# A change to a kernel

A Trainium2 kernel in raw Bass. Each change is traced through the code before it is run; then its result is given, and at the end why.

## The inputs

From the reference program:

~~~python
D_MODEL = 1024
BATCH = 1
SEQ = 256
DEPTH = 1
CHUNK = 64
Q_BLOCK = 128
EPS = 1e-6
D_ATTN = D_MODEL // 2
HEAD_DIM = 64
N_HEADS = D_ATTN // HEAD_DIM
N_IDX_HEADS = 4
IDX_DIM = 64
TOPK_MAX = 256
D_POOL = D_MODEL // 2
POOL_WINDOWS = (2, 4, 8, 16)
N_POOL_GROUPS = len(POOL_WINDOWS)
POOL_GROUP_DIM = D_POOL // N_POOL_GROUPS
N_BRANCH = 2
N_EXPERTS = 32
TOP_K_EXPERTS = 4
D_EXPERT = D_MODEL
SWIGLU_LIMIT = 7.0
SWIGLU_ALPHA = 1.702
_WIDTHS = (D_ATTN, D_ATTN, D_ATTN, N_IDX_HEADS * IDX_DIM, IDX_DIM, N_IDX_HEADS, D_POOL, N_BRANCH * D_MODEL)
D_IN_PROJ = sum(_WIDTHS)
SPLIT_OFFSETS = tuple(int(v) for v in np.cumsum(_WIDTHS)[:-1])
kernel_name = "hybrid_dsa_pool_moe_block"
_drawn_inputs = setup_inputs
def setup_inputs(seed: int = 0) -> dict:
    key = jax.random.key(seed)
    ks = jax.random.split(key, 20)
    f32 = jnp.float32
    nrm = lambda k, shape, s: jax.random.normal(k, shape, f32) * s
    return {
        "x": nrm(ks[0], (BATCH, SEQ, D_MODEL), 1.0),
        "attn_norm_g": 1.0 + nrm(ks[1], (DEPTH, D_MODEL), 0.05),
        "w_in": nrm(ks[2], (DEPTH, D_MODEL, D_IN_PROJ), D_MODEL ** -0.5),
        "q_norm_g": 1.0 + nrm(ks[3], (DEPTH, HEAD_DIM), 0.05),
        "k_norm_g": 1.0 + nrm(ks[4], (DEPTH, HEAD_DIM), 0.05),
        "pool_w": nrm(ks[5], (DEPTH, N_POOL_GROUPS, POOL_GROUP_DIM, POOL_GROUP_DIM), POOL_GROUP_DIM ** -0.5),
        "pool_b": nrm(ks[6], (DEPTH, D_POOL), 0.02),
        "pool_scale": 1.0 + nrm(ks[7], (DEPTH, D_POOL), 0.05),
        "w_branch_attn": nrm(ks[8], (DEPTH, D_ATTN, D_MODEL), D_ATTN ** -0.5),
        "w_branch_pool": nrm(ks[9], (DEPTH, D_POOL, D_MODEL), D_POOL ** -0.5),
        "w_out": nrm(ks[10], (DEPTH, D_MODEL, D_MODEL), D_MODEL ** -0.5),
        "ffn_norm_g": 1.0 + nrm(ks[11], (DEPTH, D_MODEL), 0.05),
        "router_w": nrm(ks[12], (DEPTH, D_MODEL, N_EXPERTS), D_MODEL ** -0.5),
        "router_b": nrm(ks[13], (DEPTH, N_EXPERTS), 0.01),
        "expert_w1": nrm(ks[14], (DEPTH, N_EXPERTS, D_MODEL, 2 * D_EXPERT), D_MODEL ** -0.5),
        "expert_b1": nrm(ks[15], (DEPTH, N_EXPERTS, 2 * D_EXPERT), 0.02),
        "expert_w2": nrm(ks[16], (DEPTH, N_EXPERTS, D_EXPERT, D_MODEL), D_EXPERT ** -0.5),
        "expert_b2": nrm(ks[17], (DEPTH, N_EXPERTS, D_MODEL), 0.02),
    }
def setup_inputs(seed=0):
    import zlib
    import numpy as np
    out = dict(_drawn_inputs(seed))
    spreads = {}
    factors = {'q_norm_g': 4.13, 'k_norm_g': 3.072, 'expert_b1': 5.503, 'expert_b2': 6.362}
    for name, (base, spread) in spreads.items():
        noise = np.random.default_rng([zlib.crc32(name.encode()), seed]).standard_normal(out[name].shape)
        drawn = base * np.exp(spread * noise) if base else spread * noise
        out[name] = __import__('jax').numpy.asarray(drawn.astype(out[name].dtype))
    for name, factor in factors.items():
        out[name] = (out[name] * factor).astype(out[name].dtype)
    return out
~~~

## The kernel

This version passes the check below. Parts that the changes do not touch are left out, as marked.

~~~python
from contextlib import ExitStack
import concourse.bass as bass
from concourse import mybir
F32 = mybir.dt.float32
I32 = mybir.dt.int32
U32 = mybir.dt.uint32
ALU = mybir.AluOpType
ACT = mybir.ActivationFunctionType
AX_X = mybir.AxisListType.X
P = 128
BANK = 512
EPS = 1e-6
# ... lines 13 to 17 left out
TOP_EXPERTS = 4
# ... lines 19 to 21 left out
SLOTS = 64
FIRST_SLOTS = 64
def block_kernel(nc, x, attn_norm_g, w_in, q_norm_g, k_norm_g, pool_w, pool_b, pool_scale,
                 w_branch_attn, w_branch_pool, w_out, ffn_norm_g, router_w, router_b,
                 expert_w1, expert_b1, expert_w2, expert_b2, out):
    _, T, D = x.shape
    HD = q_norm_g.shape[1]
    DA = w_branch_attn.shape[1]
    H = DA // HD
    G = len(POOL_WINDOWS)
    E = router_w.shape[2]
    FE = expert_w2.shape[2]
    IH, ID = 4, 64
    TT = T // P
    KD = D // P
    KA = DA // P
    TOPK = min(TOPK_MAX, T // 4)
    KEYS = [P * (tt + 1) for tt in range(TT)]
    KEY_AT = [0, KEYS[0]]
    KEYS_ALL = sum(KEYS)
    COL_IQ = 3 * DA
    COL_IK = COL_IQ + IH * ID
    COL_IW = COL_IK + ID
    COL_U = COL_IW + IH
    COL_G = COL_U + DA
    W_IDX = COL_U - COL_IQ
# ... lines 48 to 50 left out
    B_WA, B_WP, B_WO = B_G0 + 4, B_G0 + 5, B_G0 + 6
# ... lines 52 to 57 left out
    with ExitStack() as ctx:
        def sb(name, shape, dt=F32):
            return ctx.enter_context(nc.sbuf_tensor(name, shape, dt))
        def sem(name):
            return ctx.enter_context(nc.semaphore(name))
        ring = sb("ring", [P, RING, 2048])
        S0 = SLOT_W1[1]
        def scratch(slot, at, size):
            flat = ring[:, :, :].rearrange("p s n -> p (s n)")
            base = (S0 + slot) * 2048 + at
            return flat[:, base:base + size]
        hT = scratch(0, 0, KD * T).rearrange("p (k t) -> p k t", k=KD)
# ... lines 70 to 72 left out
        attnT = scratch(1, 1024, KA * T).rearrange("p (k t) -> p k t", k=KA)
        qT = scratch(2, 0, KA * T).rearrange("p (k t) -> p k t", k=KA)
        kT = scratch(2, 1024, KA * T).rearrange("p (k t) -> p k t", k=KA)
# ... lines 76 to 78 left out
        mergedT = scratch(5, 0, KD * T).rearrange("p (k t) -> p k t", k=KD)
        probsT = scratch(6, 1024, H * KEYS_ALL)
        iqT = scratch(6, 1024, 2 * T).rearrange("p (b t) -> p b t", b=2)
        ikT = scratch(6, 1536, T)
        relu = scratch(6, 1792, IH * KEYS_ALL).rearrange("p (h n) -> p h n", h=IH)
# ... lines 84 to 101 stand in the diff
        ones = sb("ones", [P, P])
        before = sb("before", [P, P])
        slot_id = sb("slot_id", [P, 2 * SLOTS])
        expert_id = sb("expert_id", [P, TOP_EXPERTS * E])
        slot_fb = expert_id
        rw = sb("rw", [P, KD, E])
        rb = sb("rb", [P, E])
        unselected = work[:, 3, 0:KEYS_ALL]
        vec_rows = sb("vec_rows", [26, P])
        vecs = sb("vecs", [P, 26])
        V_G1, V_G2, V_PB, V_PS, V_QK = 0, 8, 16, 20, 24
        pool_wsb = sb("pool_wsb", [P, G, P])
# ... lines 114 to 124 left out
        rt8 = sb("rt8", [P, TT, 8])
        ri8 = sb("ri8", [P, TT, 8], U32)
        rid = sb("rid", [P, TT, 8])
        rexp = sb("rexp", [P, TT, 8])
        rsum = sb("rsum", [P, TT, 4])
# ... lines 130 to 136 stand in the diff
        bank = [ctx.enter_context(nc.psum_tensor(f"bank{i}", [P, BANK], F32)) for i in range(8)]
        acc = bank[0:4]
        ps_gate, ps_lin, ps_out, ps_gather = bank[4:8]
        x_in = [sem(f"x_in{i}") for i in range(TT)]
        small_in = sem("small_in")
        block_in = [sem(f"block_in{i}") for i in range(N_BLOCKS)]
        b2_in = sem("b2_in")
# ... lines 144 to 165 stand in the diff
                self.eng, self.step, self.n = eng, step, 0
            def link(self, ins):
                self.n += 1
                ins.then_inc(self.step, 1)
                self.eng.wait_ge(self.step, self.n)
# ... lines 171 to 173 left out
        def block_w(i, width, rows=KD):
            return at_block(i)[:, 0:rows * width].rearrange("p (k n) -> p k n", k=rows)
        def heads(ap):
            return ap.rearrange("p (h d) -> p h d", h=H)
        def logit_ps(tt, h):
            if tt == 0:
                return bank[2 + h % 2][:, (h // 2) * P:(h // 2 + 1) * P]
            return bank[(4 if h % 2 == 0 else 0) + h // 4][:, (h // 2 % 2) * T:(h // 2 % 2 + 1) * T]
# ... lines 182 to 185 left out
        PROB_AT = {u: BANK * j + P * i for j, job in enumerate(PROB_JOBS) for i, u in enumerate(job)}
        GATE_BANK = [2, 3, 4, 5]
        def w1_slot(parity, c):
            return ring[:, SLOT_W1[parity] + c, :]
        def w2_slot(c):
            return ring[:, SLOT_W2 + c, :]
        def w1_dram(e, c):
            return expert_w1[0][bass.ds(e, 1), c * P:(c + 1) * P, :].rearrange("a p n -> p (a n)")
        def w2_dram(e, c):
# ... lines 195 to 219 stand in the diff
            for j in range(4):
                mm = pe.transpose(ps_gate[:, j * P:(j + 1) * P], act_e[:, j * P:(j + 1) * P], ident[:, :])
            return mm
        def down(pe, w, c):
            for k in (2 * c, 2 * c + 1):
                at = (k % 4) * P + (k // 4) * SLOTS
                for half in range(2):
                    col = (k % 2) * D + half * BANK
# ... lines 228 to 254 stand in the diff
                sp.dma_start(xs[:, tt, :], x[0, tt * P:(tt + 1) * P, :]).then_inc(x_in[tt], 16)
            def used(i):
                done, n = {B_IDX: (s["iw_ps"], 1), B_K: (s["k_ps"], TT), B_Q: (s["q_ps"], TT), B_V: (s["v_ps"], TT),
                           B_U: (s["uT_ps"], 2), B_WA: (s["branch_ps"], 2 * TT), B_WP: (s["branch_ps"], 2 * TT),
                           B_WO: (s["out_ps"], 2 * TT)}.get(i, (s["gate_ps"], TT * (i - B_G0 + 1)))
                sp.wait_ge(done, n)
            def load_block(i):
                if i == B_IDX:
                    dst, src = block_w(i, W_IDX), w_in[0][:, COL_IQ:COL_U]
                elif i < B_WA:
                    col = {B_K: DA, B_Q: 0, B_V: 2 * DA, B_U: COL_U}.get(i, COL_G + (i - B_G0) * BANK)
                    dst, src = block_w(i, BANK), w_in[0][:, col:col + BANK]
                elif i == B_WA:
                    dst, src = block_w(i, D, KA), w_branch_attn[0]
                elif i == B_WP:
                    dst, src = block_w(i, D, KA), w_branch_pool[0]
                else:
                    half = i - B_WO
                    dst, src = block_w(i, D, KD // 2), w_out[0][half * D // 2:(half + 1) * D // 2, :]
                if i >= POSITIONS:
                    used(i - POSITIONS)
                sp.dma_start(dst, src.rearrange("(k p) n -> p k n", p=P)).then_inc(block_in[i], 16)
            def load_w1(e, parity, c):
                sp.dma_start(w1_slot(parity, c), w1_dram(e, c)).then_inc(w1_in[parity][c], 16)
            def load_w2(e, c):
                sp.dma_start(w2_slot(c).rearrange("p (k n) -> p k n", k=2), w2_dram(e, c)).then_inc(w2_in[c], 16)
            for i in range(N_BLOCKS):
                load_block(i)
                if i == B_IDX:
                    sp.wait_ge(s["vec_row_ok"], 16 * 6)
# ... lines 285 to 297 left out
            sp.wait_ge(s["mergedT_ps"], 2 * TT)
# ... lines 299 to 307 left out
            def w1_of(e, parity):
                for c in range(W1_CHUNKS):
                    if c < W1_CHUNKS - 1:
                        sp.wait_ge(w1_used, e * (W1_CHUNKS - 1) + (c + 3 - 2 * W1_CHUNKS))
                    else:
                        sp.wait_ge(gemm1, e - 1)
                    load_w1(e, parity, c)
            def w2_of(e):
                for c in range(W2_CHUNKS):
                    if c < W2_CHUNKS - 1:
                        sp.wait_ge(w2_used, e * (W2_CHUNKS - 1) + (c + 2 - W2_CHUNKS))
                    else:
                        sp.wait_ge(gemm2, e)
# ... lines 321 to 331 stand in the diff
            sp.wait_ge(s["most_ok"], 1)
            most_reg = sp.value_load(most_i[0:1, 0:1], min_val=0, max_val=T)
            with sp.If(most_reg > FIRST_SLOTS):
                with sp.Fori(0, PASSES) as r:
                    with sp.Fori(0, E) as e:
                        sp.wait_ge(acc_done, (r * E + e) * (2 * TT) + 2 * TT)
                        for c in range(W1_CHUNKS):
                            sp.dma_start(w1_slot(0, c), w1_dram(e, c)).then_inc(f_w, 16)
                        for c in range(W2_CHUNKS):
                            sp.dma_start(w2_slot(c).rearrange("p (k n) -> p k n", k=2), w2_dram(e, c)).then_inc(f_w, 16)
            for j in range(2 * TT):
                tt, cols = j // 2, slice((j % 2) * BANK, (j % 2 + 1) * BANK)
                sp.wait_ge(s["result_ok"], j + 1)
                sp.dma_start(out[0, tt * P:(tt + 1) * P, cols], xs[:, tt, cols]).then_inc(s["stored"], 16)
            sp.wait_ge(s["stored"], 16 * 2 * TT)
        @block.gpsimd
        def _(pool):
            chain = Chain(pool, pool_step)
            chain.link(nc.gpsimd.memset(ident[:, :], 0.0))
            nc.gpsimd.affine_select(out=ident[:, :], in_=ident[:, :], compare_op=ALU.not_equal, fill=1.0,
                                    base=0, pattern=[[-1, P]], channel_multiplier=1).then_inc(s["ident_ok"], 1)
            chain.link(nc.gpsimd.memset(ones[:, :], 1.0))
            nc.gpsimd.affine_select(out=before[:, :], in_=ones[:, :], compare_op=ALU.is_gt, fill=0.0,
                                    base=0, pattern=[[1, P]], channel_multiplier=-1).then_inc(s["consts"], 1)
            nc.gpsimd.iota(slot_id[:, :], [[0, 2], [1, SLOTS]], base=1, channel_multiplier=0,
                           allow_small_or_imprecise_dtypes=True).then_inc(s["consts"], 1)
            nc.gpsimd.iota(expert_id[:, :], [[0, TOP_EXPERTS], [1, E]], base=0, channel_multiplier=0,
                           allow_small_or_imprecise_dtypes=True).then_inc(s["consts"], 1)
            chain.link(nc.gpsimd.iota(inv_count[:, :, :], [[0, G], [1, 16]], base=1, channel_multiplier=0,
                                      allow_small_or_imprecise_dtypes=True))
            for g, w in enumerate(POOL_WINDOWS):
                nc.gpsimd.tensor_scalar_min(inv_count[:, g, :], inv_count[:, g, :], float(w)).then_inc(s["consts"], 1)
            pool.wait_ge(s["uT_sb"], 2)
            pool.wait_ge(s["inv_ok"], 1)
            src = uT
            for j in range(G):
                dst = (sumT, diffT)[j % 2]
# ... lines 369 to 375 left out
                nc.gpsimd.tensor_tensor(diffT[:, j, :], diffT[:, j, :], uT[:, j, :], ALU.subtract).then_inc(s["diff_ok"], 1)
                src = dst
        @block.scalar
        def _(act):
# ... lines 380 to 420 left out
            for tt in range(TT):
                act.wait_ge(s["dots_ps"], tt + 1)
                for r in range(2):
                    src = bank[2 + 2 * tt + r][:, 0:2 * KEYS[tt]].rearrange("p (b n) -> p b n", b=2)
                    dst = relu[:, r:IH:2, KEY_AT[tt]:KEY_AT[tt] + KEYS[tt]]
# ... lines 426 to 459 left out
            for b in range(2):
                act.wait_ge(s["pooled_ps"], b + 1)
                for g in (2 * b, 2 * b + 1):
                    chain.link(nc.scalar.activation(pooledT[:, g, :], bank[b][:, (g % 2) * T:(g % 2 + 1) * T], ACT.Identity,
                                                    bias=vecs[:, V_PB + g:V_PB + g + 1]))
                    nc.scalar.activation(pooledT[:, g, :], pooledT[:, g, :], ACT.Copy,
                                         scale=vecs[:, V_PS + g:V_PS + g + 1]).then_inc(s["pooled_sb"], 1)
            sigmoids(3)
            for j in range(2 * TT):
                act.wait_ge(s["mergedT_ps"], j + 1)
                tt, half = j // 2, j % 2
                nc.scalar.copy(mergedT[:, 4 * half:4 * half + 4, tt * P:(tt + 1) * P],
                               bank[6 + half][:, :].rearrange("p (k t) -> p k t", k=4)).then_inc(s["mergedT_sb"], 1)
            act.wait_ge(s["attn_ps"], TT)
            act.dma_start(b2_all, expert_b2[0]).then_inc(b2_in, 16)
            for tt in range(TT):
                part = stats[:, 1, 2 * tt:2 * tt + 1]
                rms = stats[:, 1, 2 * tt + 1:2 * tt + 2]
                act.wait_ge(s["x1_ok"], 2 * tt + 1)
                chain.link(nc.scalar.activation(hTe, xs[:, tt, 0:BANK], ACT.Square, accum_out=part))
                chain.link(nc.scalar.activation(part, part, ACT.Identity, bias=eps[:, 0:1], scale=1.0 / D))
                for b in range(2 - tt):
                    act.wait_ge(s["x1T_ps"], 2 * tt + b + 1)
                    nc.scalar.copy(x1T[:, 2 * tt + b, :, :], bank[4 + 2 * tt + b][:, :].rearrange("p (k t) -> p k t", k=4)).then_inc(s["x1T_act"], 1)
                act.wait_ge(s["x1_ok"], 2 * tt + 2)
                chain.link(nc.scalar.activation(hTe, xs[:, tt, BANK:D], ACT.Square, accum_out=rms))
                nc.scalar.activation(rms, rms, ACT.Sqrt, bias=part, scale=1.0 / D).then_inc(s["x1_rms"], 1)
                if tt:
                    act.wait_ge(s["weightT_ps"], 1)
                    nc.scalar.copy(weightT[:, 0:P], ps_lin[0:E, 0:P]).then_inc(s["weightT_sb"], 1)
                act.wait_ge(s["rt_top"], tt + 1)
                nc.scalar.activation(rexp[:, tt, 0:TOP_EXPERTS], rt8[:, tt, 0:TOP_EXPERTS], ACT.Exp,
                                     bias=rsum[:, tt, 0:1], accum_out=rsum[:, tt, 1:2]).then_inc(s["rt_exp"], 1)
# ... lines 493 to 519 stand in the diff
            nc.vector.memset(eps[:, :], EPS).then_inc(s["vec_ok"], 1)
            dve.wait_ge(s["vec_ps"], 1)
            nc.vector.tensor_copy(vecs[:, :], ps_out[:, 0:26]).then_inc(s["vec_ok"], 1)
            for tt in range(TT):
                dve.wait_ge(s["x_rms"], tt + 1)
                chain.link(nc.vector.reciprocal(stats[:, 0, TT + tt:TT + tt + 1], stats[:, 0, TT + tt:TT + tt + 1]))
                nc.vector.tensor_scalar(xn[:, tt, :], xs[:, tt, :], stats[:, 0, TT + tt:TT + tt + 1], None, ALU.mult).then_inc(s["x_norm"], 1)
            dve.wait_ge(s["vec_ok"], 2)
            for tt in range(TT):
                dve.wait_ge(s["xT_ps"], 2 * tt + 1)
                gain = vecs[:, V_G1:V_G1 + 4].rearrange("p (k a) -> p k a", a=1).to_broadcast([P, 4, P])
                nc.vector.tensor_tensor(hT[:, 0:4, tt * P:(tt + 1) * P], bank[2 * tt][:, :].rearrange("p (k t) -> p k t", k=4),
                                        gain, ALU.mult).then_inc(s["hT_dve"], 1)
            dve.wait_ge(s["consts"], 3 + G)
            nc.vector.reciprocal(inv_count[:, :, :], inv_count[:, :, :]).then_inc(s["inv_ok"], 1)
            chain.link(nc.vector.tensor_tensor(qk_gain[:, :], vecs[:, V_QK:V_QK + 1], vecs[:, V_QK + 1:V_QK + 2], ALU.mult))
            chain.link(nc.vector.tensor_scalar(qk_gain[:, :], qk_gain[:, :], HD ** -0.5, None, ALU.mult))
            def norm_heads(n, src, dst):
                dve.wait_ge(s["kq_sq"], n + 1)
                nc.vector.tensor_reduce(head_ss[:, n, :], heads(squares), AX_X, ALU.add).then_inc(s["kq_ss"], 1)
                dve.wait_ge(s["kq_rms"], n + 1)
                chain.link(nc.vector.reciprocal(head_ss[:, n, :], head_ss[:, n, :]))
                inv = head_ss[:, n, :].rearrange("p (h a) -> p h a", a=1).to_broadcast([P, H, HD])
                nc.vector.tensor_tensor(heads(dst), heads(src), inv, ALU.mult).then_inc(s["kq_norm"], 1)
            for tt in range(TT):
                norm_heads(tt, bank[tt][:, :], kn[:, tt, :])
            dve.wait_ge(s["iw_sb"], 1)
            for tt in range(TT):
                keys = slice(KEY_AT[tt], KEY_AT[tt] + KEYS[tt])
                dve.wait_ge(s["relu_ok"], 2 * tt + 2)
# ... lines 550 to 574 left out
                nc.vector.tensor_scalar(neg_max[:, tt, :], max_l[:, tt, :], -1.0, None, ALU.mult).then_inc(s["negmax"], 1)
            dve.wait_ge(small_in, 16 * 7)
            gain = vecs[:, V_G2:V_G2 + KD].rearrange("p (k a) -> p k a", a=1).to_broadcast([P, KD, E])
# ... lines 578 to 583 left out
                nc.vector.tensor_tensor(heads(attn[:, tt, :]), heads(bank[tt][:, :]), inv, ALU.mult).then_inc(s["attn_ok"], 1)
            for tt in range(TT):
                dve.wait_ge(s["attnT_ps"], tt + 1)
                nc.vector.tensor_copy(attnT[:, :, tt * P:(tt + 1) * P], bank[6 + tt][:, :].rearrange("p (k t) -> p k t", k=KA)).then_inc(s["attnT_sb"], 1)
            dve.wait_ge(s["gate_sb"], 4 * TT)
            for j in range(2 * TT):
                tt, half = j // 2, j % 2
# ... lines 591 to 596 left out
                nc.vector.tensor_tensor(merged[:, tt, cols], merged[:, tt, cols], g_p, ALU.add).then_inc(s["merge_ok"], 1)
            def add_out(j):
                tt, half = j // 2, j % 2
                cols = slice(half * BANK, (half + 1) * BANK)
                dve.wait_ge(s["out_ps"], j + 1)
                nc.vector.tensor_tensor(xs[:, tt, cols], xs[:, tt, cols], bank[j][:, :], ALU.add).then_inc(s["x1_ok"], 1)
            hot = onehot[:, 0, :].rearrange("p (k e) -> p k e", k=TOP_EXPERTS)
            weighted = onehot[:, 1, :].rearrange("p (k e) -> p k e", k=TOP_EXPERTS)
            def choose(tt):
# ... lines 606 to 609 left out
                nc.vector.scalar_tensor_tensor(out=logit[:, tt, :], in0=bank[7 - tt][:, 0:E],
                                               scalar=rstd, in1=rb[:, :], op0=ALU.mult, op1=ALU.add).then_inc(s["logits2_read"], 1)
# ... lines 612 to 615 left out
                ids = rid[:, tt, 0:TOP_EXPERTS].rearrange("p (k a) -> p k a", a=1).to_broadcast([P, TOP_EXPERTS, E])
                chain.link(nc.vector.tensor_tensor(hot, expert_id[:, :].rearrange("p (k e) -> p k e", k=TOP_EXPERTS), ids, ALU.is_equal))
                nc.vector.tensor_reduce(chosen[:, tt, :], onehot[:, 0, :].rearrange("p (k e) -> p e k", k=TOP_EXPERTS), AX_X, ALU.add).then_inc(s["rt_ok"], 1)
                nc.vector.tensor_scalar(rsum[:, tt, 0:1], rt8[:, tt, 0:1], -1.0, None, ALU.mult).then_inc(s["rt_top"], 1)
                nc.vector.tensor_scalar(xn[:, tt, :], xs[:, tt, :], rstd, None, ALU.mult).then_inc(s["x1n_ok"], 1)
            def weigh(tt):
                dve.wait_ge(s["rt_exp"], tt + 1)
                chain.link(nc.vector.reciprocal(rsum[:, tt, 2:3], rsum[:, tt, 1:2]))
                share = rexp[:, tt, 0:TOP_EXPERTS].rearrange("p (k a) -> p k a", a=1).to_broadcast([P, TOP_EXPERTS, E])
                chain.link(nc.vector.scalar_tensor_tensor(out=weighted, in0=hot, scalar=rsum[:, tt, 2:3], in1=share, op0=ALU.mult, op1=ALU.mult))
                nc.vector.tensor_reduce(weight[:, tt, :], onehot[:, 1, :].rearrange("p (k e) -> p e k", k=TOP_EXPERTS), AX_X, ALU.add).then_inc(s["weight_ok"], 1)
            def locate(tt):
                dve.wait_ge(s["place_ps"], tt + 1)
                nc.vector.scalar_tensor_tensor(out=place[:, tt, :], in0=ps_gate[:, tt * E:(tt + 1) * E], scalar=1.0,
                                               in1=chosen[:, tt, :], op0=ALU.add, op1=ALU.mult).then_inc(s["place_ok"], 1)
                dve.wait_ge(s["place_ok"], tt + 1)
                nc.vector.tensor_scalar(pick[:, tt, :], slot_id[:, 0:SLOTS], place[:, tt, 0:1], None, ALU.is_equal).then_inc(s["first_pick"], 1)
# ... lines 633 to 637 left out
            dve.wait_ge(s["x1T_ps"], 2 * TT)
            nc.vector.tensor_copy(x1T[:, 3, :, :], bank[7][:, :].rearrange("p (k t) -> p k t", k=4)).then_inc(s["x1T_dve"], 1)
            locate(0)
            choose(1)
            locate(1)
# ... lines 643 to 660 stand in the diff
                dve.wait_ge(gate_ok, e + 1)
                dve.wait_ge(lin_ok, e + 1)
                nc.vector.scalar_tensor_tensor(out=lin_e, in0=lin_e, scalar=1.0, in1=gate_e, op0=ALU.add,
                                               op1=ALU.mult).then_inc(half_ok, 1)
                dve.wait_ge(half_ok, e + 1)
# ... lines 666 to 680 stand in the diff
                expert(2 * i + 2, 0)
            expert(E - 3, 1)
            expert(E - 2, 0, more2=False)
            expert(E - 1, 1, more=False)
            most_reg = dve.value_load(most_i[0:1, 0:1], min_val=0, max_val=T)
# ... lines 686 to 701 stand in the diff
                        dve.wait_ge(f_gate, n + 1)
                        dve.wait_ge(f_lin, n + 1)
                        nc.vector.scalar_tensor_tensor(out=lin_e, in0=lin_e, scalar=1.0, in1=gate_e, op0=ALU.add,
                                                       op1=ALU.mult).then_inc(f_half, 1)
                        dve.wait_ge(f_half, n + 1)
                        dve.wait_ge(f_sig, n + 1)
                        nc.vector.tensor_tensor(act_e, lin_e, sig_e, ALU.mult).then_inc(f_glu, 1)
                dve.wait_ge(acc_done, 2 * TT * (PASSES * E + 1))
            for j in range(2 * TT):
                tt, half = j // 2, j % 2
                cols = slice(half * BANK, (half + 1) * BANK)
                dve.wait_ge(acc_done, j + 1)
                nc.vector.tensor_tensor(xs[:, tt, cols], xs[:, tt, cols], acc[j][:, :], ALU.add).then_inc(s["result_ok"], 1)
        @block.tensor
        def _(pe):
            pe.wait_ge(s["ident_ok"], 1)
            pe.wait_ge(s["vec_row_ok"], 16 * 6)
            pe.transpose(ps_out[:, 0:26], vec_rows[:, :], ident[0:26, 0:26]).then_inc(s["vec_ps"], 1)
            for tt in range(TT):
                pe.wait_ge(s["x_norm"], tt + 1)
                for b in range(2):
                    for j in range(4):
                        mm = pe.transpose(bank[2 * tt + b][:, j * P:(j + 1) * P], xn[:, tt, (4 * b + j) * P:(4 * b + j + 1) * P], ident[:, :])
                    mm.then_inc(s["xT_ps"], 1)
            pe.wait_ge(s["hT_dve"], TT)
            pe.wait_ge(s["hT_act"], 4 * TT)
            pe.wait_ge(s["vec_ok"], 2)
# ... lines 729 to 733 left out
            mm.then_inc(s["idx_ps"], 1)
# ... lines 735 to 753 left out
            for tt in range(TT):
                for b in range(2):
                    for r in range(2):
                        rows = slice(ID * r, ID * (r + 1))
# ... lines 758 to 768 left out
            for n in range(2 * TT):
                src, dst, done = (kn, bank[n], s["kT_ps"]) if n < TT else (qn, bank[4 + n], s["qT_ps"])
# ... lines 771 to 777 left out
            for tt in range(TT):
                for h in range(H):
                    rows = slice(HD * (h % 2), HD * (h % 2 + 1))
# ... lines 781 to 802 left out
            def attend(tt):
                for h in range(H):
                    for kb in range(tt + 1):
                        at = PROB_AT[(tt, h, kb)]
# ... lines 807 to 843 left out
            def branches(j):
                tt, half = j // 2, j % 2
# ... lines 846 to 853 left out
            def transpose_merged(tt):
                for half in range(2):
# ... lines 856 to 858 left out
                    else:
                        pe.wait_ge(s["attnT_sb"], TT)
                    for j in range(4):
                        mm = pe.transpose(bank[6 + half][:, j * P:(j + 1) * P], merged[:, tt, (4 * half + j) * P:(4 * half + j + 1) * P], ident[:, :])
                    mm.then_inc(s["mergedT_ps"], 1)
            def project_out(tt, half):
                pe.wait_ge(s["mergedT_sb"], 2 * tt + 2)
# ... lines 866 to 869 left out
                mm.then_inc(s["out_ps"], 1)
            def transpose_x1(tt, b):
                pe.wait_ge(s["x1_ok"], 2 * tt + b + 1)
# ... lines 873 to 875 left out
            def route(tt):
                for k in range(KD):
                    if k == 0:
                        pe.wait_ge(s["x1T_act"], 2 + tt)
                    if tt and k == KD // 2:
                        pe.wait_ge(s["x1T_dve"], 1)
                    mm = pe.matmul(bank[7 - tt][:, 0:E], x1T[:, 2 * tt + k // 4, k % 4, :], rw[:, k, :], start=(k == 0), stop=(k == KD - 1))
                mm.then_inc(s["logits2_ps"], 1)
            def place_tokens(tt):
                pe.wait_ge(s["rt_ok"], tt + 1)
                for at, w in (((0, before), (E, ones), (2 * E, ones)), ((E, before), (2 * E, ones)))[tt]:
                    mm = pe.matmul(ps_gate[:, at:at + E], w[:, :], chosen[:, tt, :], start=(tt == 0 and at == 0),
                                   stop=True, skip_group_check=True)
                mm.then_inc(s["place_ps"], 1)
            def transpose_weight(tt):
                pe.wait_ge(s["weight_ok"], tt + 1)
                pe.transpose((ps_gather if tt else ps_lin)[0:E, tt * P:(tt + 1) * P], weight[:, tt, :], ident[:, :]).then_inc(s["weightT_ps"], 1)
# ... lines 893 to 901 stand in the diff
            branches(3)
            for i in (B_WO, B_WO + 1):
                pe.wait_ge(block_in[i], 16)
            pe.wait_ge(s["pooled_sb"], G)
            project_out(0, 0)
            transpose_merged(1)
            project_out(0, 1)
            pe.wait_ge(s["merge_ok"], 2 * TT)
# ... lines 910 to 913 left out
            pe.wait_ge(s["mergedT_sb"], 2 * TT)
# ... lines 915 to 917 left out
            pe.wait_ge(s["consts"], 3 + G)
# ... lines 919 to 921 left out
            transpose_x1(1, 1)
            route(1)
            pe.wait_ge(s["weightT_sb"], 1)
            pe.wait_ge(b2_in, 16)
            start_acc(0)
# ... lines 927 to 941 stand in the diff
                    mm = up(pe, w1_slot(parity, k), k)
                    if k < W1_CHUNKS - 1:
                        mm.then_inc(w1_used, 1)
# ... lines 945 to 968 stand in the diff
                    if c < W2_CHUNKS - 1:
                        mm.then_inc(w2_used, 1)
                mm.then_inc(gemm2, 1)
            expert(0, 0, 1, first=True)
            with pe.Fori(0, E // 2 - 1) as i:
                expert(2 * i + 1, 1, i + 1)
# ... lines 975 to 988 stand in the diff
                    for k in range(W1_CHUNKS):
                        mm = up(pe, w1_slot(0, k), k)
                    mm.then_inc(f_g1, 1)
                    pe.wait_ge(f_glu, n + 1)
                    transpose_act(pe).then_inc(f_actT, 1)
                    pe.wait_ge(f_actTs, n + 1)
# ... lines 995 to 1002 stand in the diff
_OUTS = [((1, 256, 1024), "float32")]
def kernel(**inputs):
    import numpy as _np
    import concourse.bacc as _bacc
    from concourse import mybir as _mybir
# ... lines 1008 to 1020 left out
~~~

## The check

Each version is built for the chip and then run in the instruction-level simulator with its race detector on. The run must end, and the outputs must be finite and agree with the reference within bounds. A version can fail by a data race, a semaphore race, a deadlock, NaN or inf, wrong values, a read of memory that it has not written, or a refusal by the build. The simulator fills memory that was never written with NaN and refuses most reads of bytes that still belong to an earlier tile.

## Change 1, to the kernel above

~~~diff
--- before.py
+++ after.py
@@ -84,18 +84,20 @@
         score = scratch(7, 1280, KEYS_ALL)
         xs = sb("xs", [P, TT, D])
         xn = sb("xn", [P, TT, D])
-        work = sb("work", [P, 7, BANK])
+        work = sb("work", [P, 8, BANK])
         squares, diffT, pooledT, v = (work[:, 0], work[:, 1:3], work[:, 3:5], work[:, 5:7])
         diffT = diffT.rearrange("p a (b t) -> p (a b) t", b=2)
         pooledT = pooledT.rearrange("p a (b t) -> p (a b) t", b=2)
         uT = xn[:, 0, :].rearrange("p (g t) -> p g t", g=G)
         sumT = xn[:, 1, :].rearrange("p (g t) -> p g t", g=G)
         x1T = work[:, 1:5].rearrange("p a (b t) -> p a b t", b=4)
-        hTe, act_e, gate_e, sig_e, lin_e, actT_e, out_e = (work[:, i] for i in range(7))
+        hTe, act_e, gate_e, sig_e, lin_e, actT_e = (work[:, i] for i in range(6))
+        rows_e = lin_e
+        out_pair = work[:, 6:8]
         b2_all = work[0:E, 5:7, :].rearrange("p a n -> p (a n)")
         pick = sb("pick", [P, TT, SLOTS])
         put = sb("put", [P, TT, 2 * SLOTS])
-        putT = sb("putT", [P, 2, TT * P])
+        putT = sb("putT", [P, TT * P])
         bias_pick = sb("bias_pick", [P, 4, SLOTS])
         b1_rows = sb("b1_rows", [P, BANK])
         ident = sb("ident", [P, P])
@@ -130,7 +132,7 @@
         onehot = sb("onehot", [P, 2, TOP_EXPERTS * E])
         chosen = sb("chosen", [P, TT, E])
         weight = sb("weight", [P, TT, E])
-        weightT = sb("weightT", [E, T])
+        weightT = pool_wsb[0:E, 0:2, :].rearrange("p g d -> p (g d)")
         place = sb("place", [P, TT, E])
         most = sb("most", [1, 8])
         most_i = sb("most_i", [1, 8], I32)
@@ -144,22 +146,21 @@
         w1_in = [[sem(f"w1_in{p}_{c}") for c in range(W1_CHUNKS)] for p in range(2)]
         w2_in = [sem(f"w2_in{c}") for c in range(W2_CHUNKS)]
         w1_used, w2_used = sem("w1_used"), sem("w2_used")
-        names = """consts inv_ok ident_ok vec_row_ok vec_ps vec_ok x_sq x_rms x_norm xT_ps hT_dve hT_act
-            idx_ps iw_ps idx_sb iw_sb k_ps q_ps kq_sq kq_ss kq_rms kq_norm dots_ps relu_ok topk_done
-            mask_ok v_ps v_sb kT_ps kT_sb qT_ps qT_sb qk_gain_ok logit_ps masked negmax prob_ok uT_ps uT_sb sum_ok
-            gate_ps gate_sb probT_ps probT_sb attn_ps rden_ok attn_ok attnT_ps attnT_sb diff_ok
-            pooled_ps pooled_sb branch_ps merge_ok mergedT_ps mergedT_sb out_ps x1_ok x1_sq x1_rms
+        names = """consts inv_ok ident_ok vec_row_ok vec_ps vec_ok x_rms x_norm xT_ps hT_dve hT_act
+            idx_ps iw_ps idx_sb iw_sb k_ps q_ps kq_sq kq_ss kq_rms kq_norm dots_ps relu_ok mask_ok v_ps v_sb kT_ps kT_sb qT_ps qT_sb logit_ps masked negmax prob_ok uT_ps uT_sb
+            gate_ps gate_sb probT_ps probT_sb attn_ps attn_ok attnT_ps attnT_sb diff_ok
+            pooled_ps pooled_sb branch_ps merge_ok mergedT_ps mergedT_sb out_ps x1_ok x1_rms
             x1n_ok x1T_ps x1T_act x1T_dve rw_ok logits2_ps rt_top rt_exp rt_ok weight_ok logits2_read weightT_ps weightT_sb first_pick place_ps
-            place_ok most_ok acc_init result_ok stored bias_ok""".split()
+            place_ok most_ok result_ok stored bias_ok""".split()
         s = {n: sem(n) for n in names}
         dve_step, act_step, pool_step = sem("dve_step"), sem("act_step"), sem("pool_step")
         pick_ok, gathered, hTe_ok, gemm1, gate_ok, sig_ok, half_ok, glu_ok = (
             sem(n) for n in "pick_ok gathered hTe_ok gemm1 gate_ok sig_ok half_ok glu_ok".split())
-        put_ps, put_sb, actT_ps, actT_sb, gemm2, out_ok, scattered, lin_ok = (
-            sem(n) for n in "put_ps put_sb actT_ps actT_sb gemm2 out_ok scattered lin_ok".split())
+        put_ok, put_ps, put_sb, actT_ps, actT_sb, gemm2, out_ok, out2_ok, lin_ok, rows_ok, rowsT_ps = (
+            sem(n) for n in "put_ok put_ps put_sb actT_ps actT_sb gemm2 out_ok out2_ok lin_ok rows_ok rowsT_ps".split())
         acc_done = sem("acc_done")
-        f_w, f_pick, f_ps, f_hT, f_g1, f_gate, f_sig, f_lin, f_half, f_glu, f_actT, f_actTs, f_g2, f_out, f_slot, f_mm = (
-            sem("f_" + n) for n in "w pick ps hT g1 gate sig lin half glu actT actTs g2 out slot mm".split())
+        f_w, f_pick, f_ps, f_hT, f_g1, f_gate, f_sig, f_lin, f_half, f_glu, f_actT, f_actTs, f_g2, f_out, f_ids, f_rows, f_rowsT = (
+            sem("f_" + n) for n in "w pick ps hT g1 gate sig lin half glu actT actTs g2 out ids rows rowsT".split())
         block = ctx.enter_context(nc.Block())
         class Chain:
             def __init__(self, eng, step):
@@ -195,25 +196,30 @@
             return expert_w2[0][bass.ds(e, 1), c * 2 * P:(c + 1) * 2 * P, :].rearrange(
                 "a (k p) n -> p (a k) n", p=P)
         PASSES = -(-(T - FIRST_SLOTS) // SLOTS)
+        AHEAD = 3
         PASS_DMAS = W1_CHUNKS + W2_CHUNKS
-        def gather(pe):
-            for k in range(KD):
-                for tt in range(TT):
-                    mm = pe.matmul(ps_gather[:, k * SLOTS:(k + 1) * SLOTS], xn[:, tt, k * P:(k + 1) * P],
-                                   pick[:, tt, :], start=(tt == 0), stop=(tt == TT - 1))
+        def gather(pe, tt):
+            for half in range(2):
+                mm = pe.matmul(ps_gather[SLOTS * half:SLOTS * (half + 1), :], pick[:, tt, :],
+                               xn[:, tt, half * BANK:(half + 1) * BANK], start=(tt == 0), stop=(tt == TT - 1))
             return mm
-        def transpose_put(pe, dst=ps_lin[:, 0:T]):
-            for tt in range(TT):
-                mm = pe.transpose(dst[:, tt * P:(tt + 1) * P], put[:, tt, :], ident[:, :])
+        def transpose_rows(pe):
+            for j in range(4):
+                mm = pe.transpose(ps_gather[:, j * P:(j + 1) * P], rows_e[:, j * P:(j + 1) * P], ident[:, :])
+            return mm
+        def transpose_put(pe):
+            for tt in range(TT):
+                mm = pe.transpose(ps_out[:, tt * P:(tt + 1) * P], put[:, tt, :], ident[:, :])
             return mm
         def up_bias(pe):
             for q in range(4):
                 dst = (ps_gate, ps_lin)[q // 2][SLOTS * (q % 2):SLOTS * (q % 2 + 1), :]
                 pe.matmul(dst, bias_pick[:, q, :], b1_rows[:, :], start=True, stop=False)
         def up(pe, w, k):
+            at = (k % 4) * P + (k // 4) * SLOTS
             for q in range(4):
                 dst = (ps_gate, ps_lin)[q // 2][SLOTS * (q % 2):SLOTS * (q % 2 + 1), :]
-                mm = pe.matmul(dst, hTe[:, k * SLOTS:(k + 1) * SLOTS], w[:, q * BANK:(q + 1) * BANK],
+                mm = pe.matmul(dst, hTe[:, at:at + SLOTS], w[:, q * BANK:(q + 1) * BANK],
                                start=False, stop=(k == KD - 1))
             return mm
         def transpose_act(pe):
@@ -228,27 +234,31 @@
                     mm = pe.matmul(ps_out[SLOTS * half:SLOTS * (half + 1), :], actT_e[:, at:at + SLOTS],
                                    w[:, col:col + BANK], start=(k == 0), stop=(k == 2 * W2_CHUNKS - 1))
             return mm
-        def scatter(pe, buf, done=None):
+        def scatter(pe, rows, done=None):
             for tt in range(TT):
                 for half in range(2):
-                    rows = slice(SLOTS * half, SLOTS * (half + 1))
-                    mm = pe.matmul(acc[2 * tt + half][:, :], putT[rows, buf, tt * P:(tt + 1) * P], out_e[rows, :],
+                    mm = pe.matmul(acc[2 * tt + half][:, :], putT[rows, tt * P:(tt + 1) * P], out_pair[rows, half, :],
                                    start=False, stop=True, skip_group_check=True)
                     if done is not None:
                         mm.then_inc(done, 1)
-        def build_picks(ids, e):
-            for tt in range(TT):
-                nc.vector.tensor_scalar(pick[:, tt, :], ids[:, 0:SLOTS], place[:, tt, bass.ds(e, 1)], None, ALU.is_equal)
+        def build_pick(ids, e):
+            for tt in range(TT):
+                last = nc.vector.tensor_scalar(pick[:, tt, :], ids[:, 0:SLOTS], place[:, tt, bass.ds(e, 1)], None, ALU.is_equal)
+            return last
+        def build_put(ids, e):
+            for tt in range(TT):
                 last = nc.vector.tensor_scalar(put[:, tt, :], ids[:, :], place[:, tt, bass.ds(e, 1)],
                                                weight[:, tt, bass.ds(e, 1)], ALU.is_equal, ALU.mult)
             return last
         def build_bias_pick(e):
             one = ident[:, :].rearrange("p (q e) -> p q e", q=4)[:, :, bass.ds(e, 1)]
             return nc.vector.tensor_copy(bias_pick[:, :, :], one.to_broadcast([P, 4, SLOTS]))
-        def gathered_out():
-            gain = vecs[:, V_G2:V_G2 + KD].rearrange("p (k a) -> p k a", a=1).to_broadcast([P, KD, SLOTS])
-            return nc.vector.tensor_tensor(hTe.rearrange("p (k n) -> p k n", k=KD),
-                                           ps_gather[:, :].rearrange("p (k n) -> p k n", k=KD), gain, ALU.mult)
+        def rowsT_out():
+            gain = vecs[:, V_G2:V_G2 + KD].rearrange("p (h j a) -> p j h a", h=2, a=1).to_broadcast([P, 4, 2, SLOTS])
+            return nc.vector.tensor_tensor(hTe.rearrange("p (j h n) -> p j h n", j=4, h=2),
+                                           ps_gather[:, :].rearrange("p (j h n) -> p j h n", j=4, h=2), gain, ALU.mult)
+        def halves(parity):
+            return slice(SLOTS * parity, SLOTS * (parity + 1))
         @block.sync
         def _(sp):
             for tt in range(TT):
@@ -321,11 +331,16 @@
                     load_w2(e, c)
             w1_of(2, 0)
             w2_of(1)
-            with sp.Fori(0, E // 2 - 2) as i:
+            with sp.Fori(0, AHEAD) as i:
                 w1_of(2 * i + 3, 1)
                 w2_of(2 * i + 2)
                 w1_of(2 * i + 4, 0)
                 w2_of(2 * i + 3)
+            with sp.Fori(AHEAD, E // 2 - 2) as i:
+                w2_of(2 * i + 2)
+                w1_of(2 * i + 3, 1)
+                w2_of(2 * i + 3)
+                w1_of(2 * i + 4, 0)
             w2_of(E - 2)
             w1_of(E - 1, 1)
             w2_of(E - 1)
@@ -493,27 +508,42 @@
                 if tt == 0:
                     nc.scalar.activation(stats[:, 0, 0:1], eps[:, 0:1], ACT.Sqrt).then_inc(act_step, 1)
                     chain.n += 1
+            act.wait_ge(gathered, 1)
+            nc.scalar.copy(rows_e, ps_gather[:, :]).then_inc(rows_ok, 1)
             act.wait_ge(s["weightT_ps"], 2)
             nc.scalar.copy(weightT[:, P:T], ps_gather[0:E, P:T]).then_inc(s["weightT_sb"], 1)
-            def expert(e):
+            def expert(e, parity, last=False):
                 act.wait_ge(gate_ok, e + 1)
                 nc.scalar.activation(sig_e, gate_e, ACT.Sigmoid, scale=SWIGLU_ALPHA).then_inc(sig_ok, 1)
+                act.wait_ge(put_ps, e + 1)
+                nc.scalar.copy(putT[halves(parity), :], ps_out[halves(parity), 0:T]).then_inc(put_sb, 1)
+                if not last:
+                    act.wait_ge(gathered, e + 2)
+                    act.wait_ge(glu_ok, e + 1)
+                    nc.scalar.copy(rows_e, ps_gather[:, :]).then_inc(rows_ok, 1)
                 act.wait_ge(actT_ps, e + 1)
                 nc.scalar.copy(actT_e, ps_gate[:, :]).then_inc(actT_sb, 1)
                 act.wait_ge(gemm2, e + 1)
-                nc.scalar.copy(out_e, ps_out[:, :]).then_inc(out_ok, 1)
-            with act.Fori(0, E) as e:
-                expert(e)
+                nc.scalar.copy(out_pair[halves(parity), 0, :], ps_out[0:SLOTS, :]).then_inc(out_ok, 1)
+            with act.Fori(0, E // 2 - 1) as i:
+                expert(2 * i, 0)
+                expert(2 * i + 1, 1)
+            expert(E - 2, 0)
+            expert(E - 1, 1, last=True)
             act.wait_ge(s["most_ok"], 1)
             most_reg = act.value_load(most_i[0:1, 0:1], min_val=0, max_val=T)
             with act.If(most_reg > FIRST_SLOTS):
                 with act.Fori(0, PASSES * E) as n:
+                    act.wait_ge(f_ps, n + 1)
+                    nc.scalar.copy(putT[halves(0), :], ps_out[halves(0), 0:T])
+                    nc.scalar.copy(rows_e, ps_gather[:, :]).then_inc(f_rows, 1)
                     act.wait_ge(f_gate, n + 1)
                     nc.scalar.activation(sig_e, gate_e, ACT.Sigmoid, scale=SWIGLU_ALPHA).then_inc(f_sig, 1)
                     act.wait_ge(f_actT, n + 1)
                     nc.scalar.copy(actT_e, ps_gate[:, :]).then_inc(f_actTs, 1)
                     act.wait_ge(f_g2, n + 1)
-                    nc.scalar.copy(out_e, ps_out[:, :]).then_inc(f_out, 1)
+                    for half in range(2):
+                        nc.scalar.copy(out_pair[halves(0), half, :], ps_out[halves(half), :]).then_inc(f_out, 1)
         @block.vector
         def _(dve):
             chain = Chain(dve, dve_step)
@@ -643,18 +673,14 @@
             chain.link(nc.vector.tensor_reduce(most[0:1, 0:1], ps_gate[0:1, 2 * E:3 * E], AX_X, ALU.max))
             nc.vector.tensor_copy(most_i[0:1, 0:1], most[0:1, 0:1]).then_inc(s["most_ok"], 1)
             build_bias_pick(0).then_inc(s["bias_ok"], 1)
-            dve.wait_ge(gathered, 1)
-            gathered_out().then_inc(hTe_ok, 1)
             weigh(1)
-            nc.vector.tensor_scalar(slot_fb[:, :], slot_id[:, :], float(FIRST_SLOTS - SLOTS), None, ALU.add).then_inc(f_slot, 1)
-            dve.wait_ge(s["weight_ok"], TT)
-            for tt in range(TT):
-                nc.vector.tensor_scalar(put[:, tt, :], slot_id[:, :], place[:, tt, 0:1], weight[:, tt, 0:1],
-                                        ALU.is_equal, ALU.mult).then_inc(pick_ok, 1)
-            dve.wait_ge(put_ps, 1)
-            nc.vector.tensor_copy(putT[:, 0, :], ps_out[:, T:2 * T]).then_inc(put_sb, 1)
-            build_picks(slot_id, 1).then_inc(pick_ok, 1)
-            def expert(e, buf, more=True, more2=True):
+            nc.vector.tensor_scalar(slot_fb[:, :], slot_id[:, :], float(FIRST_SLOTS - SLOTS), None, ALU.add).then_inc(f_ids, 1)
+            def following(e, more=True):
+                dve.wait_ge(rowsT_ps, e + 1)
+                rowsT_out().then_inc(hTe_ok, 1)
+                if more:
+                    build_pick(slot_id, e + 1).then_inc(pick_ok, 1)
+            def expert(e, parity, more=True, more2=True):
                 dve.wait_ge(gemm1, e + 1)
                 nc.vector.tensor_scalar(gate_e, ps_gate[:, :], SWIGLU_LIMIT, None, ALU.min).then_inc(gate_ok, 1)
                 nc.vector.tensor_scalar(lin_e, ps_lin[:, :], SWIGLU_LIMIT, -SWIGLU_LIMIT, ALU.min, ALU.max).then_inc(lin_ok, 1)
@@ -666,15 +692,15 @@
                 dve.wait_ge(sig_ok, e + 1)
                 nc.vector.tensor_tensor(act_e, lin_e, sig_e, ALU.mult).then_inc(glu_ok, 1)
                 if more:
-                    following(e + 1, 1 - buf, more2)
-            def following(e, buf, more):
-                dve.wait_ge(gathered, e + 1)
-                gathered_out().then_inc(hTe_ok, 1)
-                build_bias_pick(e).then_inc(s["bias_ok"], 1)
-                dve.wait_ge(put_ps, e + 1)
-                nc.vector.tensor_copy(putT[:, buf, :], ps_lin[:, 0:TT * P]).then_inc(put_sb, 1)
-                if more:
-                    build_picks(slot_id, e + 1).then_inc(pick_ok, 1)
+                    build_bias_pick(e + 1).then_inc(s["bias_ok"], 1)
+                    following(e + 1, more2)
+                    dve.wait_ge(put_ps, e + 1)
+                    build_put(slot_id, e + 1).then_inc(put_ok, 1)
+                dve.wait_ge(gemm2, e + 1)
+                nc.vector.tensor_copy(out_pair[halves(parity), 1, :], ps_out[SLOTS:P, :]).then_inc(out2_ok, 1)
+            following(0)
+            dve.wait_ge(s["weight_ok"], TT)
+            build_put(slot_id, 0).then_inc(put_ok, 1)
             expert(0, 0)
             with dve.Fori(0, E // 2 - 2) as i:
                 expert(2 * i + 1, 1)
@@ -686,16 +712,16 @@
             with dve.If(most_reg > FIRST_SLOTS):
                 with dve.Fori(0, PASSES) as r:
                     dve.wait_ge(acc_done, r * (2 * TT * E) + 2 * TT)
-                    nc.vector.tensor_scalar(slot_fb[:, :], slot_fb[:, :], float(SLOTS), None, ALU.add).then_inc(f_mm, 1)
+                    nc.vector.tensor_scalar(slot_fb[:, :], slot_fb[:, :], float(SLOTS), None, ALU.add).then_inc(f_ids, 1)
                     with dve.Fori(0, E) as e:
                         n = r * E + e
-                        dve.wait_ge(f_mm, r + 1)
+                        dve.wait_ge(f_ids, r + 2)
                         dve.wait_ge(acc_done, n * (2 * TT) + 2 * TT)
                         build_bias_pick(e)
-                        build_picks(slot_fb, e).then_inc(f_pick, 1)
-                        dve.wait_ge(f_ps, n + 1)
-                        nc.vector.tensor_copy(putT[:, 0, :], ps_lin[:, 0:TT * P])
-                        gathered_out().then_inc(f_hT, 1)
+                        build_pick(slot_fb, e)
+                        build_put(slot_fb, e).then_inc(f_pick, 1)
+                        dve.wait_ge(f_rowsT, n + 1)
+                        rowsT_out().then_inc(f_hT, 1)
                         dve.wait_ge(f_g1, n + 1)
                         nc.vector.tensor_scalar(gate_e, ps_gate[:, :], SWIGLU_LIMIT, None, ALU.min).then_inc(f_gate, 1)
                         nc.vector.tensor_scalar(lin_e, ps_lin[:, :], SWIGLU_LIMIT, -SWIGLU_LIMIT, ALU.min, ALU.max).then_inc(f_lin, 1)
@@ -893,9 +919,6 @@
             def start_acc(j):
                 return pe.matmul(acc[j][:, :], weightT[:, (j // 2) * P:(j // 2 + 1) * P], b2_all[:, (j % 2) * BANK:(j % 2 + 1) * BANK],
                                  start=True, stop=True, skip_group_check=True)
-            def bring(e):
-                pe.wait_ge(pick_ok, e + 2)
-                gather(pe).then_inc(gathered, 1)
             for j in range(3):
                 branches(j)
             transpose_merged(0)
@@ -927,15 +950,13 @@
             place_tokens(1)
             for tt in range(TT):
                 pe.wait_ge(s["first_pick"], tt + 1)
-                for k in range(KD):
-                    mm = pe.matmul(ps_gather[:, k * SLOTS:(k + 1) * SLOTS], xn[:, tt, k * P:(k + 1) * P],
-                                   pick[:, tt, :], start=(tt == 0 and k == 0), stop=True, skip_group_check=True)
+                mm = gather(pe, tt)
             mm.then_inc(gathered, 1)
+            pe.wait_ge(rows_ok, 1)
+            transpose_rows(pe).then_inc(rowsT_ps, 1)
             def expert(e, parity, w1_round, first=False, last=False):
                 pe.wait_ge(hTe_ok, e + 1)
                 pe.wait_ge(s["bias_ok"], e + 1)
-                if not first:
-                    pe.wait_ge(put_sb, e + 1)
                 up_bias(pe)
                 for k in range(W1_CHUNKS):
                     pe.wait_ge(w1_in[parity][k], w1_round * 16)
@@ -945,24 +966,28 @@
                 mm.then_inc(gemm1, 1)
                 if first:
                     transpose_weight(1)
-                    pe.wait_ge(pick_ok, 2)
-                    transpose_put(pe, ps_out[:, T:2 * T]).then_inc(put_ps, 1)
                     pe.wait_ge(s["weightT_sb"], 2)
                     for j in range(1, 2 * TT):
                         mm = start_acc(j)
-                    mm.then_inc(s["acc_init"], 1)
                 else:
                     pe.wait_ge(out_ok, e)
-                    scatter(pe, 1 - parity)
+                    pe.wait_ge(out2_ok, e)
+                    if parity == 0:
+                        scatter(pe, slice(0, P))
+                pe.wait_ge(put_ok, e + 1)
+                transpose_put(pe).then_inc(put_ps, 1)
                 if not last:
-                    bring(e + 1)
+                    pe.wait_ge(pick_ok, e + 1)
+                    for tt in range(TT):
+                        mm = gather(pe, tt)
+                    mm.then_inc(gathered, 1)
                 pe.wait_ge(glu_ok, e + 1)
                 transpose_act(pe).then_inc(actT_ps, 1)
                 if not last:
-                    transpose_put(pe).then_inc(put_ps, 1)
+                    pe.wait_ge(rows_ok, e + 2)
+                    transpose_rows(pe).then_inc(rowsT_ps, 1)
+                pe.wait_ge(put_sb, e + 1)
                 pe.wait_ge(actT_sb, e + 1)
-                if first:
-                    pe.wait_ge(put_sb, 1)
                 for c in range(W2_CHUNKS):
                     pe.wait_ge(w2_in[c], e * 16 + 16)
                     mm = down(pe, w2_slot(c), c)
@@ -975,14 +1000,19 @@
                 expert(2 * i + 2, 0, i + 2)
             expert(E - 1, 1, E // 2, last=True)
             pe.wait_ge(out_ok, E)
-            scatter(pe, 1, acc_done)
+            pe.wait_ge(out2_ok, E)
+            scatter(pe, slice(0, P), acc_done)
             pe.wait_ge(s["most_ok"], 1)
             most_reg = pe.value_load(most_i[0:1, 0:1], min_val=0, max_val=T)
             with pe.If(most_reg > FIRST_SLOTS):
                 with pe.Fori(0, PASSES * E) as n:
                     pe.wait_ge(f_pick, n + 1)
                     transpose_put(pe)
-                    gather(pe).then_inc(f_ps, 1)
+                    for tt in range(TT):
+                        mm = gather(pe, tt)
+                    mm.then_inc(f_ps, 1)
+                    pe.wait_ge(f_rows, n + 1)
+                    transpose_rows(pe).then_inc(f_rowsT, 1)
                     pe.wait_ge(f_hT, n + 1)
                     up_bias(pe)
                     pe.wait_ge(f_w, n * (16 * PASS_DMAS) + 16 * PASS_DMAS)
@@ -995,8 +1025,8 @@
                     for c in range(W2_CHUNKS):
                         mm = down(pe, w2_slot(c), c)
                     mm.then_inc(f_g2, 1)
-                    pe.wait_ge(f_out, n + 1)
-                    scatter(pe, 0, acc_done)
+                    pe.wait_ge(f_out, n * 2 + 2)
+                    scatter(pe, halves(0), acc_done)
 _INS = ["x", "attn_norm_g", "w_in", "q_norm_g", "k_norm_g", "pool_w", "pool_b", "pool_scale", "w_branch_attn",
         "w_branch_pool", "w_out", "ffn_norm_g", "router_w", "router_b", "expert_w1", "expert_b1", "expert_w2",
         "expert_b2"]
~~~

### Trace

1. Diff in order.
- Storage: `work` grows to 8 rows. `rows_e` aliases `lin_e` (row 4), `out_pair` is rows 6:8, `putT` loses its second buffer, and `weightT` moves into `pool_wsb[0:E, 0:2]`.
- Semaphores: seven names leave `names` and `scattered` goes. `put_ok`, `out2_ok`, `rows_ok`, `rowsT_ps` are added. `f_slot`/`f_mm` become `f_ids`, and `f_rows`, `f_rowsT` are new.
- Helpers: `gather` puts slots on partitions, `transpose_rows` turns them, and `up` changes its columns. `transpose_put` goes to `ps_out`, `scatter` takes rows, picks and puts are split, and `rowsT_out` is new.
- SP: load order changes after `AHEAD = 3`.
- ACT: copies `rows_e`, `putT`, and one output half.
- DVE: `following`, `expert` and the prologue are reordered, and it copies the other output half.
- PE: prologue, `expert`, final scatter and fallback.

2. Space and names. `work` adds 2048 B per partition, `putT` frees 1024 and `weightT` frees 1024, so net 0. Semaphores: minus 7, plus 3, plus 1, so fewer. Printed code uses no removed name; omitted lines cannot be checked.

3. Gather layout. Half h writes `ps_gather[64h:64h+64, :]` from `xn` columns 512h..512h+511, both tiles accumulating with `start=(tt == 0)`. Does the second half's start clear the first's bits? The Trainium skill's PSUM page makes the zero region bank by quadrants written; 0-63 and 64-127 are disjoint. `transpose_rows` block j gives column j*128 + 64h + slot for feature block k = 4h + j. `up` reads `(k % 4) * P + (k // 4) * SLOTS`: k=0 at 0, k=5 at 192, k=7 at 448, all matching. The gain, `(h j a) -> p j h a`, gives V_G2 + 4h + j. It has three free dims and a single PSUM tensor input, so it is legal.

4. Prologue. PE gathers, `gathered` = 1; ACT copies `rows_e`, `rows_ok` = 1; PE transposes, `rowsT_ps` = 1; DVE writes `hTe`, `hTe_ok` = 1, and builds pick 1, `pick_ok` = 1. Is x1T row 4 still being read when ACT overwrites it? `route(1)` precedes the gather on PE, whose matmuls complete in order, so `gathered` covers it. DVE's `weigh(1)` needs `rt_exp` 2, which ACT raises before waiting for `gathered`. No cycle.

5. `weightT` over `pool_wsb`: ACT has already waited `pooled_ps` 2, so the pooling reads are over before the first copy. Both 128-column parts are written before `start_acc` reads them (`weightT_sb` 1 and 2). `b2_all` in rows 5:7 is read by `start_acc(1..3)` before PE's `transpose_act`; ACT writes `actT_e` after `actT_ps` 1 and `out_pair` after `gemm2` 1. Ordered.

6. PE expert 0. `transpose_weight(1)` overwrites `ps_gather` after `hTe_ok` 1; ACT's read ends by `weightT_sb` 2, ahead of the next gather. `put_ok` 1 comes from `build_put(0)` after `weight_ok` 2. `pick_ok` 1 is pick 1, wanted by the gather for expert 1. Bank 6 last held logits for tile 1, read in `choose(1)` before `put_ok`.

7. Expert e generally: ACT raises `sig_ok`, copies putT after `put_ps` e+1, then rows after `gathered` e+2 and `glu_ok` e+1. PE waits `glu_ok`, issues `actT_ps`, waits `rows_ok` e+2, raises `rowsT_ps` e+2. ACT's putT and rows copies do not need `actT_ps`, so no circle. DVE then takes `rowsT_ps` e+2, builds pick e+2, waits `put_ps` e+1, builds put e+1, waits `gemm2` e+1. PE's `down` needs none of that DVE work.

8. Does `rows_e` clash with `lin_e`? ACT writes after `glu_ok` e+1, DVE's last read. DVE writes `lin_e` for e+1 only after its own wait on `rowsT_ps` e+2. Closed both ways.

9. Removed `put_sb` wait before `up_bias`: it guarded `ps_lin`, which no longer holds put. `ps_gate` is guarded by `actT_sb`, waited before the previous down. `ps_lin`'s reader finished by `glu_ok`. `bias_pick` is rewritten after `gemm1`, past its reading matmuls.

10. Pairing. e=0 writes halves 0:64, e=1 writes 64:128, e=2 scatters all 128 rows. e=30 scatters 28 and 29; the tail scatters 30 and 31. `put` repeats the slot ids twice, so `ps_out[64:128, 0:T]` holds the same transpose as rows 0:64 and odd experts copy correctly. `out_pair[.., 0]` takes rows 0:64 (columns 0:512), `out_pair[.., 1]` rows 64:128 (512:1024). `put_sb` was waited within each expert, and `out_ok`, `out2_ok` e before the scatter. `putT` overwrite at e=2 waits `put_ps` 3, issued after that scatter. At e=3 the upper half waits later still. `out_pair` overwrite waits `gemm2`.

11. Do ACT and DVE collide in `ps_out` after `gemm2`? ACT reads partitions 0:64, DVE 64:128. The Trainium skill's PSUM page says different quadrants of one bank may be accessed together, measured clean. Their destinations are separate bytes. PE rewrites `ps_out` only after both `out_ok` and `out2_ok`; `down` additionally waits `put_sb`, so ACT's put copy is finished.

12. Trips. ACT loop covers 0..29, then 30, 31; DVE 0, 1..28, 29, 30, 31; PE 0, 1..30, 31. `gathered` ends at 1+31 = 32, and ACT at e=30 waits 32. `pick_ok` at PE e=30 needs 31: DVE's 29 calls `following(30)`, giving 31. `put_ok` reaches 32 in DVE's 30. Exact.

13. SP. Loop one loads w1 3..8 and w2 2..7. Loop two starts w2(8), w1(9), w2(9), w1(10) and ends w2(29), w1(30); then w2(30), w1(31), w2(31). w2(8) waits expert 7's down, whose weights are loaded; w2(9) waits down(8), and w1(8) is loaded. w1(10) after that feeds expert 10 only. No missing or duplicate load, and the use counts are indexed by expert, so reordering leaves them right.

14. Fallback. `f_ids` is 1 before, r+2 after each update, matching the wait. `f_pick`, `f_ps`, `f_rows`, `f_rowsT`, `f_hT` form a chain. ACT's uncounted putT copy precedes the counted rows copy on a strict FIFO. Two `f_out` increments match `n * 2 + 2`. `scatter(halves(0))` reads both row sets of `out_pair[0:64]`, filled by the two copies. `acc_done` still gains 4 per expert, and DVE waits on it before rebuilding picks and puts.

15. Forecast: no fault is visible. The riskiest access is ACT's `rows_e` write over `lin_e`, closed by `act.wait_ge(glu_ok, e + 1)` and DVE's `rowsT_ps` wait. Residual doubt lies in omitted lines and the shared `ps_out` bank.

Verdict before the run: it passes the check (chance of passing: 86 in 100).

### Result

The version passed the check.

## Why change 1 passed

A near version failed with a data race:

~~~text
PsumBankConflict: PSUM bank conflict (core 0): PE WRITE(bank6) and the earlier Activation READ(bank6) both use PSUM bank 6, partitions 0-31, and nothing orders them: the earlier instruction is Activation instruction #111 and engine PE is only synchronized with Activation instructions through #110.
Prior Instruction I-920 : ACT TensorCopy wait:S[gemm2]>=R[Activation_tmp_906] out=[dt.float32@work_set+3072:[[4096, 64], [1, 512]]] in=[dt.float32@bank6_set:[[512, 64], [1, 512]]]  update:S[out_ok]++1
[cut]
~~~

From that version to this one:

~~~diff
--- before.py
+++ after.py
@@ -148,5 +148,6 @@
         w1_used, w2_used = sem("w1_used"), sem("w2_used")
         names = """consts inv_ok ident_ok vec_row_ok vec_ps vec_ok x_rms x_norm xT_ps hT_dve hT_act
-            idx_ps iw_ps idx_sb iw_sb k_ps q_ps kq_sq kq_ss kq_rms kq_norm dots_ps relu_ok             mask_ok v_ps v_sb kT_ps kT_sb qT_ps qT_sb logit_ps masked negmax prob_ok uT_ps uT_sb             gate_ps gate_sb probT_ps probT_sb attn_ps attn_ok attnT_ps attnT_sb diff_ok
+            idx_ps iw_ps idx_sb iw_sb k_ps q_ps kq_sq kq_ss kq_rms kq_norm dots_ps relu_ok mask_ok v_ps v_sb kT_ps kT_sb qT_ps qT_sb logit_ps masked negmax prob_ok uT_ps uT_sb
+            gate_ps gate_sb probT_ps probT_sb attn_ps attn_ok attnT_ps attnT_sb diff_ok
             pooled_ps pooled_sb branch_ps merge_ok mergedT_ps mergedT_sb out_ps x1_ok x1_rms
             x1n_ok x1T_ps x1T_act x1T_dve rw_ok logits2_ps rt_top rt_exp rt_ok weight_ok logits2_read weightT_ps weightT_sb first_pick place_ps
@@ -969,8 +970,9 @@
                     for j in range(1, 2 * TT):
                         mm = start_acc(j)
-                elif parity == 0:
+                else:
                     pe.wait_ge(out_ok, e)
                     pe.wait_ge(out2_ok, e)
-                    scatter(pe, slice(0, P))
+                    if parity == 0:
+                        scatter(pe, slice(0, P))
                 pe.wait_ge(put_ok, e + 1)
                 transpose_put(pe).then_inc(put_ps, 1)
~~~

The easiest place to break is bank 6, `ps_out`, between one expert's output copies and the next expert's put transpose. `transpose_put(pe)` now writes `ps_out`, which ACT (partitions 0 to 63) and DVE (64 to 127) still read after `gemm2`. In the passing version every expert but the first runs `pe.wait_ge(out_ok, e)` and `pe.wait_ge(out2_ok, e)` before it; only `scatter` stands under `if parity == 0:`.

The near version had `elif parity == 0:` over both waits, so odd experts went to `transpose_put` without them. `put_ok` does not help: DVE raises it for the next expert before it waits for `gemm2` of the current one.

The message names ACT instruction #111, which waits on `gemm2`, reads 64 partitions of bank 6, writes `work_set+3072` (row 6 of `work`) and raises `out_ok`. That is the even expert's `out_pair` copy. The PE write is likely the following odd expert's `transpose_put`, since the message does not name that instruction. PE was synchronized only through #110, likely the `actT_e` copy.

The rule comes from the message and from the Trainium skill's PSUM page: two engines on one bank and quadrant must be ordered. The DVE half had the same gap by the code, though this message does not show it.

On a chip. No chip run of this version is shown, and a pass in the simulator leaves that open.

The trace in hindsight. The forecast was right. Step 11 decided it: "PE rewrites `ps_out` only after both `out_ok` and `out2_ok`", which holds for odd and even experts alike in the passing code. It did not point out that these waits stand outside the parity test, the one detail in which the near version differs. The recounts agree: `gathered` 32, `pick_ok` 31 for expert 30, `put_ok` 32, and experts 28 and 29 scattered at 30. Step 15 ranked `rows_e` over `lin_e` as riskiest, while the near failure was in `ps_out`, named there only as residual doubt. The pass settles the `ps_out` doubt and the left-out-line doubt of steps 2 and 15 for the simulator only; whether the fallback branch of step 14 was run is not shown.

To carry over. When a bank gains a new writer on every loop trip while a consumer of the old contents runs only on every second trip, check that the waits for the bank's readers stand outside the parity condition.
